# Normalised-activation buffer with two views, token-scale rows through TensorE for both norms, and small engine and task-order moves

A Trainium2 kernel in Tile, reviewed for correctness before it was run.

## The reference

~~~python
import jax
import jax.numpy as jnp
from jax import lax
import numpy as np
D_MODEL = 2048
BATCH = 1
SEQ = 256
DEPTH = 2
ML_HEADS = 4
ML_DIM = D_MODEL // 16
ML_WIDTH = ML_HEADS * ML_DIM
ML_CONV = 3
FORGET_BIAS_LO = 3.0
FORGET_BIAS_HI = 6.0
NEG_INIT = -1e30
RET_HEADS = 4
RET_QK = D_MODEL // 32
RET_V = D_MODEL // 16
RET_WIDTH = RET_HEADS * RET_V
RET_DECAY_BASE = 5.0
MLA_HEADS = 8
MLA_NOPE = D_MODEL // 16
ROPE_DIM = D_MODEL // 32
MLA_V = D_MODEL // 16
MLA_Q_RANK = D_MODEL // 4
MLA_KV_RANK = D_MODEL // 8
MLA_WIDTH = MLA_HEADS * MLA_V
MIX_WIDTH = ML_WIDTH + RET_WIDTH + MLA_WIDTH
IN_SIZES = (ML_WIDTH, ML_WIDTH, ML_WIDTH, ML_WIDTH, 4 * ML_HEADS,
            RET_HEADS * RET_QK, RET_HEADS * RET_QK, RET_WIDTH, RET_WIDTH,
            MLA_Q_RANK, MLA_KV_RANK, ROPE_DIM)
IN_WIDTH = sum(IN_SIZES)
D_FF = 4 * D_MODEL
CHUNK = 128
Q_BLOCK = 128
ROPE_THETA = 10000.0
EPS = 1e-6
kernel_name = 'hybrid_mlstm_retention_mla_encoder'
def _split_points():
    pts, acc = [], 0
    for s in IN_SIZES[:-1]:
        acc += s
        pts.append(acc)
    return pts
def _rms(x, g):
    xf = x.astype(jnp.float32)
    y = xf * lax.rsqrt(jnp.mean(xf * xf, axis=-1, keepdims=True) + EPS)
    return (y * g.astype(jnp.float32)).astype(x.dtype)
def _head_rms(h, g):
    B, S, H, d = h.shape
    hf = h.astype(jnp.float32)
    y = hf * lax.rsqrt(jnp.mean(hf * hf, axis=-1, keepdims=True) + EPS)
    return y.reshape(B, S, H * d) * g.astype(jnp.float32)
def _rope_tables(positions):
    half = ROPE_DIM // 2
    inv = ROPE_THETA ** (-jnp.arange(half, dtype=jnp.float32) / half)
    ang = positions.astype(jnp.float32)[..., None] * inv
    return jnp.cos(ang)[:, :, None, :], jnp.sin(ang)[:, :, None, :]
def _apply_rope(x, cos, sin):
    x1, x2 = jnp.split(x.astype(jnp.float32), 2, axis=-1)
    return jnp.concatenate([x1 * cos - x2 * sin, x2 * cos + x1 * sin], axis=-1).astype(x.dtype)
def _centred_conv(x, w):
    K = w.shape[0]
    pad = K // 2
    S = x.shape[1]
    xp = jnp.pad(x, ((0, 0), (pad, pad), (0, 0)))
    return sum(xp[:, j:j + S] * w[j] for j in range(K))
def _mlstm_chunkwise(q, k, v, log_i, log_f):
    B, H, S, d = q.shape
    nc = S // CHUNK
    qc = (q * d ** -0.5).reshape(B, H, nc, CHUNK, d)
    kc = k.reshape(B, H, nc, CHUNK, d)
    vc = v.reshape(B, H, nc, CHUNK, d)
    lic = log_i.reshape(B, H, nc, CHUNK)
    b = jnp.cumsum(log_f.reshape(B, H, nc, CHUNK), axis=-1)
    b_last = b[..., -1]
    w_end = b_last[..., None] - b + lic
    m_loc = jnp.max(w_end, axis=-1)
    e_end = jnp.exp(w_end - m_loc[..., None])
    c_loc = jnp.einsum('bhnld,bhnle,bhnl->bhnde', kc, vc, e_end)
    n_loc = jnp.einsum('bhnld,bhnl->bhnd', kc, e_end)
    def step(carry, inp):
        c, n, m = carry
        c_l, n_l, m_l, b_l = inp
        m_new = jnp.maximum(b_l + m, m_l)
        a = jnp.exp(b_l + m - m_new)
        g = jnp.exp(m_l - m_new)
        c_new = a[..., None, None] * c + g[..., None, None] * c_l
        n_new = a[..., None] * n + g[..., None] * n_l
        return (c_new, n_new, m_new), (c, n, m)
    init = (jnp.zeros((B, H, d, d), jnp.float32), jnp.zeros((B, H, d), jnp.float32),
            jnp.full((B, H), NEG_INIT, jnp.float32))
    xs = (jnp.moveaxis(c_loc, 2, 0), jnp.moveaxis(n_loc, 2, 0),
          jnp.moveaxis(m_loc, 2, 0), jnp.moveaxis(b_last, 2, 0))
    _, (c_st, n_st, m_st) = lax.scan(step, init, xs)
    c_st = jnp.moveaxis(c_st, 0, 2)
    n_st = jnp.moveaxis(n_st, 0, 2)
    m_st = jnp.moveaxis(m_st, 0, 2)
    mask = jnp.tril(jnp.ones((CHUNK, CHUNK), dtype=bool))
    d_log = jnp.where(mask, b[..., :, None] - b[..., None, :] + lic[..., None, :], -jnp.inf)
    inter_log = b + m_st[..., None]
    m_t = jnp.maximum(jnp.max(d_log, axis=-1), inter_log)
    w_intra = jnp.exp(d_log - m_t[..., None])
    w_inter = jnp.exp(inter_log - m_t)
    s = jnp.einsum('bhnld,bhnsd->bhnls', qc, kc) * w_intra
    num = (jnp.einsum('bhnls,bhnse->bhnle', s, vc)
           + w_inter[..., None] * jnp.einsum('bhnld,bhnde->bhnle', qc, c_st))
    den = jnp.sum(s, axis=-1) + w_inter * jnp.einsum('bhnld,bhnd->bhnl', qc, n_st)
    h = num / jnp.maximum(jnp.abs(den), jnp.exp(-m_t))[..., None]
    return h.reshape(B, H, S, d)
def _retention_chunkwise(q, k, v, log_gamma):
    B, H, S, dk = q.shape
    dv = v.shape[-1]
    nc = S // CHUNK
    qc = q.reshape(B, H, nc, CHUNK, dk)
    kc = k.reshape(B, H, nc, CHUNK, dk)
    vc = v.reshape(B, H, nc, CHUNK, dv)
    idx = jnp.arange(CHUNK, dtype=jnp.float32)
    diff = idx[:, None] - idx[None, :]
    lower = diff >= 0
    decay = jnp.where(lower[None], jnp.exp(jnp.where(lower, diff, 0.0)[None] * log_gamma[:, None, None]), 0.0)
    scores = jnp.einsum('bhnld,bhnsd->bhnls', qc, kc) * decay[None, :, None]
    y_intra = jnp.einsum('bhnls,bhnse->bhnle', scores, vc)
    zeta = jnp.exp((CHUNK - 1.0 - idx)[None, :] * log_gamma[:, None])
    r_loc = jnp.einsum('bhnld,bhnle,hl->bhnde', kc, vc, zeta)
    chunk_decay = jnp.exp(CHUNK * log_gamma)[None, :, None, None]
    def step(r, r_l):
        return chunk_decay * r + r_l, r
    _, r_start = lax.scan(step, jnp.zeros((B, H, dk, dv), jnp.float32), jnp.moveaxis(r_loc, 2, 0))
    r_start = jnp.moveaxis(r_start, 0, 2)
    inner = jnp.exp((idx + 1.0)[None, :] * log_gamma[:, None])
    y_inter = jnp.einsum('bhnld,bhnde->bhnle', qc, r_start) * inner[None, :, None, :, None]
    return (y_intra + y_inter).reshape(B, H, S, dv)
def _mlstm_group(q, k, v, o, gates, b_gates, w_conv, g_out):
    B, S, _ = q.shape
    qk = jax.nn.silu(_centred_conv(jnp.concatenate([q, k], axis=-1), w_conv))
    q, k = jnp.split(qk, 2, axis=-1)
    def to_heads(t):
        return t.astype(jnp.float32).reshape(B, S, ML_HEADS, ML_DIM).transpose(0, 2, 1, 3)
    qh, kh, vh = to_heads(q), to_heads(k), to_heads(v)
    gp = (gates + b_gates).astype(jnp.float32).reshape(B, S, 4, ML_HEADS).transpose(2, 0, 3, 1)
    i_fwd, f_fwd, i_bwd, f_bwd = gp[0], gp[1], gp[2], gp[3]
    def flip(t):
        return jnp.flip(t, axis=2)
    h_fwd = _mlstm_chunkwise(qh, kh, vh, i_fwd, jax.nn.log_sigmoid(f_fwd))
    h_bwd = flip(_mlstm_chunkwise(flip(qh), flip(kh), flip(vh), flip(i_bwd), jax.nn.log_sigmoid(flip(f_bwd))))
    h = (h_fwd + h_bwd).transpose(0, 2, 1, 3)
    return (jax.nn.sigmoid(o.astype(jnp.float32)) * _head_rms(h, g_out)).astype(v.dtype)
def _retention_group(q, k, v, g, cos, sin, g_out):
    B, S, _ = q.shape
    qh = _apply_rope(q.reshape(B, S, RET_HEADS, RET_QK), cos, sin).astype(jnp.float32).transpose(0, 2, 1, 3)
    kh = (_apply_rope(k.reshape(B, S, RET_HEADS, RET_QK), cos, sin).astype(jnp.float32)
          * RET_QK ** -0.5).transpose(0, 2, 1, 3)
    vh = v.astype(jnp.float32).reshape(B, S, RET_HEADS, RET_V).transpose(0, 2, 1, 3)
    log_gamma = jnp.log1p(-jnp.exp2(-RET_DECAY_BASE - jnp.arange(RET_HEADS, dtype=jnp.float32)))
    def flip(t):
        return jnp.flip(t, axis=2)
    y = (_retention_chunkwise(qh, kh, vh, log_gamma)
         + flip(_retention_chunkwise(flip(qh), flip(kh), flip(vh), log_gamma[::-1])))
    y = y.transpose(0, 2, 1, 3)
    return (jax.nn.silu(g.astype(jnp.float32)) * _head_rms(y, g_out)).astype(v.dtype)
def _mla_group(c_q, c_kv, k_rope, cos, sin, g_q_norm, w_q_up, g_kv_norm, w_kv_up):
    B, S, _ = c_q.shape
    q = (_rms(c_q, g_q_norm) @ w_q_up).reshape(B, S, MLA_HEADS, MLA_NOPE + ROPE_DIM)
    q = jnp.concatenate([q[..., :MLA_NOPE], _apply_rope(q[..., MLA_NOPE:], cos, sin)], axis=-1)
    kv = (_rms(c_kv, g_kv_norm) @ w_kv_up).reshape(B, S, MLA_HEADS, MLA_NOPE + MLA_V)
    k_nope, v = kv[..., :MLA_NOPE], kv[..., MLA_NOPE:]
    k_r = _apply_rope(k_rope[:, :, None, :], cos, sin)
    k = jnp.concatenate([k_nope, jnp.broadcast_to(k_r, (B, S, MLA_HEADS, ROPE_DIM))], axis=-1)
    scale = (MLA_NOPE + ROPE_DIM) ** -0.5
    nb = S // Q_BLOCK
    q_blocks = q.reshape(B, nb, Q_BLOCK, MLA_HEADS, MLA_NOPE + ROPE_DIM).transpose(1, 0, 2, 3, 4)
    def attend(qb):
        s = jnp.einsum('bqhd,bkhd->bhqk', qb, k).astype(jnp.float32) * scale
        p = jax.nn.softmax(s, axis=-1)
        return jnp.einsum('bhqk,bkhd->bqhd', p.astype(v.dtype), v)
    o = lax.map(attend, q_blocks)
    return o.transpose(1, 0, 2, 3, 4).reshape(B, S, MLA_WIDTH)
def _mixer(h, cos, sin, w_in, b_gates, w_conv, g_ml_out, g_ret_out, g_q_norm, w_q_up,
           g_kv_norm, w_kv_up, w_out):
    proj = h @ w_in
    (ml_q, ml_k, ml_v, ml_o, ml_gates, r_q, r_k, r_v, r_g,
     c_q, c_kv, k_rope) = jnp.split(proj, _split_points(), axis=-1)
    y_ml = _mlstm_group(ml_q, ml_k, ml_v, ml_o, ml_gates, b_gates, w_conv, g_ml_out)
    y_ret = _retention_group(r_q, r_k, r_v, r_g, cos, sin, g_ret_out)
    y_mla = _mla_group(c_q, c_kv, k_rope, cos, sin, g_q_norm, w_q_up, g_kv_norm, w_kv_up)
    y = jnp.concatenate([y_ml.astype(h.dtype), y_ret.astype(h.dtype), y_mla.astype(h.dtype)], axis=-1)
    return y @ w_out
def setup_inputs(seed: int = 0) -> dict:
    key = jax.random.key(seed)
    ks = jax.random.split(key, 20)
    def nrm(k, shape, scale):
        return jax.random.normal(k, shape, jnp.float32) * scale
    def gain(k, shape):
        return 1.0 + 0.02 * jax.random.normal(k, shape, jnp.float32)
    x = nrm(ks[0], (BATCH, SEQ, D_MODEL), 1.0)
    positions = (jax.random.randint(ks[1], (BATCH, 1), 0, 1024, dtype=jnp.int32)
                 + jnp.arange(SEQ, dtype=jnp.int32)[None, :]).astype(jnp.int32)
    forget = jnp.linspace(FORGET_BIAS_LO, FORGET_BIAS_HI, ML_HEADS, dtype=jnp.float32)
    zeros = jnp.zeros((ML_HEADS,), jnp.float32)
    b_gates = jnp.concatenate([zeros, forget, zeros, forget])[None, :] + nrm(ks[2], (DEPTH, 4 * ML_HEADS), 0.1)
    return {
        'x': x,
        'positions': positions,
        'g_mix': gain(ks[3], (DEPTH, D_MODEL)),
        'w_in': nrm(ks[4], (DEPTH, D_MODEL, IN_WIDTH), D_MODEL ** -0.5),
        'b_gates': b_gates,
        'w_conv': nrm(ks[5], (DEPTH, ML_CONV, 2 * ML_WIDTH), ML_CONV ** -0.5),
        'g_ml_out': gain(ks[6], (DEPTH, ML_WIDTH)),
        'g_ret_out': gain(ks[7], (DEPTH, RET_WIDTH)),
        'g_q_norm': gain(ks[8], (DEPTH, MLA_Q_RANK)),
        'w_q_up': nrm(ks[9], (DEPTH, MLA_Q_RANK, MLA_HEADS * (MLA_NOPE + ROPE_DIM)), MLA_Q_RANK ** -0.5),
        'g_kv_norm': gain(ks[10], (DEPTH, MLA_KV_RANK)),
        'w_kv_up': nrm(ks[11], (DEPTH, MLA_KV_RANK, MLA_HEADS * (MLA_NOPE + MLA_V)), MLA_KV_RANK ** -0.5),
        'w_out': nrm(ks[12], (DEPTH, MIX_WIDTH, D_MODEL), MIX_WIDTH ** -0.5),
        'g_ffn': gain(ks[13], (DEPTH, D_MODEL)),
        'w_ff1': nrm(ks[14], (DEPTH, D_MODEL, D_FF), D_MODEL ** -0.5),
        'w_ff2': nrm(ks[15], (DEPTH, D_FF, D_MODEL), D_FF ** -0.5),
        'g_final': gain(ks[16], (D_MODEL,)),
    }
def reference(x, positions, g_mix, w_in, b_gates, w_conv, g_ml_out, g_ret_out, g_q_norm, w_q_up,
              g_kv_norm, w_kv_up, w_out, g_ffn, w_ff1, w_ff2, g_final):
    cos, sin = _rope_tables(positions)
    for l in range(DEPTH):
        h = _rms(x, g_mix[l])
        x = x + _mixer(h, cos, sin, w_in[l], b_gates[l], w_conv[l], g_ml_out[l], g_ret_out[l],
                       g_q_norm[l], w_q_up[l], g_kv_norm[l], w_kv_up[l], w_out[l])
        u = _rms(x, g_ffn[l])
        x = x + jnp.square(jax.nn.relu(u @ w_ff1[l])) @ w_ff2[l]
    return _rms(x, g_final)
_drawn_inputs = setup_inputs
def setup_inputs(seed=0):
    import zlib
    import numpy as np
    out = dict(_drawn_inputs(seed))
    spreads = {}
    factors = {'g_mix': 2.853,
     'g_ml_out': 32.978,
     'g_ret_out': 7.621,
     'g_q_norm': 8.0,
     'g_kv_norm': 8.0,
     'g_final': 24.76,
     'g_ffn': 4.563}
    for name, (base, spread) in spreads.items():
        noise = np.random.default_rng([zlib.crc32(name.encode()), seed]).standard_normal(out[name].shape)
        drawn = base * np.exp(spread * noise) if base else spread * noise
        out[name] = jnp.asarray(drawn.astype(out[name].dtype))
    for name, factor in factors.items():
        out[name] = (out[name] * factor).astype(out[name].dtype)
    return out
~~~

## The kernel before

This version passed the check below.

Parts that the change does not touch are left out, as marked.

~~~python
import math
from contextlib import ExitStack
import numpy as np
import concourse.bass as bass
import concourse.tile as tile
from concourse import mybir
from concourse._compat import with_exitstack
F32 = mybir.dt.float32
F32R = mybir.dt.float32r
I32 = mybir.dt.int32
AF = mybir.ActivationFunctionType
ALU = mybir.AluOpType
AX = mybir.AxisListType
PSUM = bass.MemoryType.PSUM
P = 128
S = 256
D = 2048
DEPTH = 2
KT = D // P
IN_W = 4432
FF = 4 * D
NGRP = 8
CH = 1024
EPS = 1e-6
NEG = -1e30
ML_SCALE = 128 ** -0.5
MLA_SCALE = 192 ** -0.5
NRAW = 4
NHL = 4
C_MASK = 0
C_DEC = 256
C_SC = 768
C_FREQ = 784
C_W = 816
G_MIX, G_FFN, G_ML, G_RET, G_Q, G_KV, W_CONV, B_GATE, PAR_W = 0, 16, 32, 36, 40, 44, 46, 70, 86
SEVEN = (("b11", "b12"), (), ("b22",), (), (), ("b21",), ())
# ... lines 37 to 179 left out
class Stream:
# ... lines 181 to 193 left out
    def load(self, upto):
        while self.nload < min(upto, len(self.loads)):
            i = self.nload
            name, f = self.loads[i][0], self.sizes[i]
            if name in self.halves:
                if self.halves[name] == 2:
                    if name in self.held:
                        return
                    self.held[name] = self.big.tile([P, 2, CH], F32, name="s" + name,
# ... lines 203 to 206 left out
            else:
                if self.ring == self.used + NRAW:
                    return
                t = self.pool.tile([P, CH], F32, name=f"wraw{i}", tag="wraw", bufs=NRAW)
# ... lines 211 to 215 left out
    def source(self, i):
# ... lines 217 to 226 left out
        if p == 0:
            if h == 0:
                held["u"] = self.big.tile([P, 2, CH], F32, name="su", tag="big3")
# ... lines 230 to 239 left out
        src = held[{1: "u", 2: "u", 3: "b22", 4: "b12", 6: "u"}[p]][:, h, :]
        if p == 4 and h == 1:
            del held["b12"], held["b22"]
        return src
    def prep(self, upto):
        while self.nprep < min(upto, len(self.items)):
# ... lines 246 to 248 left out
            hi = self.pool.tile([P, CH], F32R, name=f"whi{i}", tag="whi", bufs=NHL)
            lo = self.pool.tile([P, CH], F32R, name=f"wlo{i}", tag="wlo", bufs=NHL)
# ... lines 251 to 260 left out
def encoder_kernel(ctx: ExitStack, tc: tile.TileContext, xin, posin, w, par, const, gfin, out, dump=None):
    nc = tc.nc
    plan = weight_plan()
    one = ctx.enter_context(tc.tile_pool(name="one", bufs=1))
    wp = ctx.enter_context(tc.tile_pool(name="wp", bufs=4))
    ap = ctx.enter_context(tc.tile_pool(name="ap", bufs=1))
    sp = ctx.enter_context(tc.tile_pool(name="sp", bufs=2))
    pm = ctx.enter_context(tc.tile_pool(name="pm", bufs=4, space=PSUM))
    pside = ctx.enter_context(tc.tile_pool(name="pside", bufs=4, space=PSUM))
    dp = ctx.enter_context(tc.tile_pool(name="dp", bufs=2, space=bass.MemoryType.DRAM))
    ctx.enter_context(tc.manual_schedule())
    V, A, T = nc.vector, nc.scalar, nc.tensor
    ws = Stream(nc, wp, ap, w, plan)
    cst = one.tile([P, C_W], F32, name="cst")
    head = one.tile([P, P + DEPTH * PAR_W], F32, name="head")
    pos = one.tile([P, 2], I32, name="pos")
    ss = one.tile([P, 2, 4], F32, name="ss")
    rs = one.tile([P, 2], F32, name="rs")
    one.tile([P, 40], F32, name="pad")
    xx = one.tile([P, 2, D], F32, name="xx")
    x = [xx[:, t, :] for t in range(2)]
    xT = one.tile([P, KT, 2, S], F32R, name="xT")
    cosf = one.tile([P, 2, 64], F32, name="cosf")
    sinf = one.tile([P, 2, 64], F32, name="sinf")
    krl = one.tile([P, S], F32R, name="krl")
    ident = head[:, :P]
    prm = head[:, P:].rearrange("p (l c) -> p l c", l=DEPTH)
    nc.sync.dma_start(out=head, in_=par)
    c0 = 0
    for i, cw in enumerate((256, 256, 512, 512, 512)):
        nc.sync.dma_start(out=xx[:, :, c0:c0 + cw],
                          in_=xin[:, c0:c0 + cw].rearrange("(t p) c -> p t c", p=P))
        c0 += cw
        ws.load(i + 1)
    nc.sync.dma_start(out=pos, in_=posin)
    nc.sync.dma_start(out=cst, in_=const)
    nc.gpsimd.memset(krl.bitcast(F32), 0.0)
    warm = sp.tile([P, 512], mybir.dt.bfloat16, name="warm", tag="junk", bufs=1)
    V.memset(warm, 0.0)
    wps = pm.tile([P, 512], F32, name="wps", tag="m")
    for _ in range(8):
        T.matmul(wps, lhsT=warm[:, :P], rhs=warm, start=True, stop=True)
    def bank(name):
        return pside.tile([P, 512], F32, name=name, tag="s")
    def sumsq(src, acc, width):
        junk = sp.tile([P, 512], mybir.dt.bfloat16, name="junk", tag="junk", bufs=1)
        A.activation(junk[:, :width], src, AF.Square, accum_out=acc)
    def rsqrt(dst, src, n, scale):
        nt = sp.tile([P, 3, n], F32, name="nt", tag=f"nt{n}", bufs=2 if n == 2 else 1)
# ... lines 310 to 319 left out
    def split(*items):
        for hi, lo, src, *g in items:
            A.activation(hi, src, AF.Copy, **({"scale": g[0]} if g else {}))
        for hi, lo, src, *g in items:
            if g:
                V.scalar_tensor_tensor(lo, src, g[0], hi.bitcast(F32), op0=ALU.mult, op1=ALU.subtract)
            else:
                V.tensor_tensor(lo, src, hi.bitcast(F32), op=ALU.subtract)
    def tr(dst, src, n=P):
        T.transpose(dst, src, ident[:n, :n])
    def mm(ps, lhsT, rhs, start=True, stop=True):
        T.matmul(ps, lhsT=lhsT, rhs=rhs, start=start, stop=stop)
    side = []
    now = [0.0]
    class Task:
        def __init__(self, gen, after, delay):
            self.gen, self.after, self.delay = gen, after, delay
            self.n, self.done, self.ready = 0, False, None
        def free(self):
            for d in self.after:
                d, n = d if isinstance(d, tuple) else (d, 1 << 30)
                if not d.done and d.n < n:
                    return False
            if self.ready is None:
                self.ready = now[0] + self.delay
            return True
        def step(self):
            try:
# ... lines 348 to 350 left out
            except StopIteration:
                self.done = True
                side.remove(self)
        def finish(self, n=1 << 30):
            for d in self.after:
                d, m = d if isinstance(d, tuple) else (d, 1 << 30)
                d.finish(m)
            while not self.done and self.n < n:
                self.step()
    def add(gen, after=(), delay=0.0):
        t = Task(gen, list(after), delay)
        side.append(t)
        return t
    def pump(us, most=2):
        now[0] += us
        for t in list(side):
            if most and t.free() and t.ready <= now[0]:
                t.step()
                most -= 1
# ... lines 370 to 372 left out
    def nat_steps(chunks, ps, lh, ll, base, first, last):
        n = sum(len(c[0]) for c in chunks)
        j = 0
        for kts, _, cw in chunks:
            hi, lo = ws.get(chunk_no[0])
            for i, k in enumerate(kts):
                whi, wlo = hi[:, i * cw:(i + 1) * cw], lo[:, i * cw:(i + 1) * cw]
                st, en = first and j == 0, last and j == n - 1
                ha, la = lh(k), ll(k)
                for t in range(2):
                    tk = slice(t * P, (t + 1) * P)
                    mm(ps[t][:, :cw], ha[:, tk], whi, st, False)
                    mm(ps[t][:, :cw], ha[:, tk], wlo, False, False)
                    mm(ps[t][:, :cw], la[:, tk], whi, False, en)
                j += 1
                pump(6 * cw / 2400)
            chunk_no[0] += 1
    def nat(chunks, lh, ll, evac):
        ps = [pm.tile([P, 512], F32, name="pm", tag="m") for _ in range(2)]
        nat_steps(chunks, ps, lh, ll, 0, True, True)
        evac(ps)
    def stat(chunks, kts, rh, rl, dst):
        for c in chunks:
            hi, lo = ws.get(chunk_no[0])
            for i, (t, k) in enumerate(c):
                whi, wlo = hi[:, i * P:(i + 1) * P], lo[:, i * P:(i + 1) * P]
                o = dst(t)
                ha, la = rh(k), rl(k)
                mm(o, whi, ha, k == kts[0], False)
                mm(o, whi, la, False, False)
                mm(o, wlo, ha, False, k == kts[-1])
                if i % 4 == 3:
                    pump(12 * 256 / 2400)
            chunk_no[0] += 1
    xt_task = {}
    def xboth(k):
        if k // 4 in xt_task:
            xt_task[k // 4].finish(1 + k % 4 // 2)
        return xT[:, k, :, :]
    def xh(k):
        return xboth(k)[:, 0, :]
    def xl(k):
        return xboth(k)[:, 1, :]
    def make_xT(b, g0, l, wait):
        for pr in range(2):
            ps = bank("xt")
            for j in range(2):
                k = 4 * b + 2 * pr + j
                for t in range(2):
                    tr(ps[:, j * S + t * P:j * S + (t + 1) * P], x[t][:, k * P:(k + 1) * P])
            k = 4 * b + 2 * pr
            split(*[(xT[:, k + j, 0, :], xT[:, k + j, 1, :], ps[:, j * S:(j + 1) * S],
                     prm[:, l, g0 + k + j:g0 + k + j + 1]) for j in range(2)])
            yield 0.8 if pr == 0 else wait
        for t in range(2):
            sumsq(x[t][:, b * 512:(b + 1) * 512], ss[:, t, b:b + 1], 512)
    def token_scale(rows_by_pe):
        tot = sp.tile([P, 2], F32, name="tot", tag="tot")
        V.tensor_reduce(tot, ss, axis=AX.X, op=ALU.add)
        yield from rsqrt(rs, tot, 2, 1.0 / D)
        if rows_by_pe:
            yield 1.0
            rsb = sp.tile([P, 2, P], F32, name="rsf", tag="rsb", bufs=1)
            ps = bank("rsf")
            for t in range(2):
                tr(ps[:, t * P:(t + 1) * P], rs[:, t:t + 1].broadcast_to([P, P]))
            V.tensor_copy(hflat(rsb), ps[:, :S])
            scale_rows.append(rsb)
            return
        rows = dp.tile([2, P], F32, name="rs_rows")
        rsb = sp.tile([P, 2, P], F32, name="rsb", tag="rsb", bufs=1)
        scale_rows.append(rsb)
        yield 2.4
        nc.scalar.dma_start(out=rows.rearrange("t p -> p t"), in_=rs)
        yield 8.0
        nc.scalar.dma_start(out=rsb, in_=rows.unsqueeze(0).broadcast_to([P, 2, P]))
    def new_xT(b, g0, l, rows_by_pe, wait=0.8):
        xt_task[b] = add(make_xT(b, g0, l, wait), [(xt_task[b - 1], 2)] if b else [])
        if b == 3:
            xt_last[:] = [add(token_scale(rows_by_pe), xt_task.values(), 1.2)]
    xt_last = []
    scale_rows = []
    def rope_tables():
        TWO_PI = 2 * math.pi
        pf = sp.tile([P, 2], F32, name="pf", tag="sqf", bufs=1)
        ang = sp.tile([P, 2, 32], F32, name="ang", tag="pT", bufs=1)
        kk = ap.tile([P, 2, 32], F32, name="kk", tag="kr")
        kh = sp.tile([P, 2, 32], F32, name="kh", tag="rp1", bufs=1)
        V.tensor_copy(pf, pos)
# ... lines 462 to 474 left out
        for _ in range(4):
            m, e = math.frexp(rem)
            q = math.ldexp(math.floor(m * 2 ** 11) / 2 ** 11, e)
            parts.append(q)
            rem -= q
        for q in parts:
# ... lines 481 to 492 left out
    def rope(dst, src, t, n):
        t1 = sp.tile([P, 512], F32, name="rp1", tag="rp1", bufs=1)[:, :n * 64]
        t2 = ap.tile([P, 512], F32, name="rp2", tag="sgx")[:, :n * 64]
        c = cosf[:, t, :].unsqueeze(1).broadcast_to([P, n, 64])
        s = sinf[:, t, :].unsqueeze(1).broadcast_to([P, n, 64])
        r3 = lambda a: a.rearrange("p (h c) -> p h c", c=64)
        dst = dst if len(dst.shape) == 3 else r3(dst)
        V.tensor_tensor(r3(t1), r3(src), c, op=ALU.mult)
        V.tensor_tensor(r3(t2), r3(src), s, op=ALU.mult)
        d4 = dst.rearrange("p h (i c) -> p h i c", i=2)
        a4, b4 = (a.rearrange("p (h i c) -> p h i c", i=2, c=32) for a in (t1, t2))
        V.tensor_tensor(d4[:, :, 0, :], a4[:, :, 0, :], b4[:, :, 1, :], op=ALU.add)
        V.tensor_tensor(d4[:, :, 1, :], a4[:, :, 1, :], b4[:, :, 0, :], op=ALU.add)
    def hflat(tl):
        return tl.rearrange("p a b -> p (a b)")
    def layer(l):
        g = prm[:, l, :]
        L = {}
        def ev_cq(ps):
            L["cq"] = ap.tile([P, 2, 512], F32, name="cq", tag="nat", bufs=2)
            L["sq"] = sp.tile([P, 2, 2], F32, name="sq", tag="sq", bufs=1)
            for t in range(2):
                A.activation(L["cq"][:, t, :], ps[t], AF.Copy, scale=rs[:, t:t + 1])
                sumsq(L["cq"][:, t, :], L["sq"][:, 0, t:t + 1], 512)
        def cq_task():
            cq = L["cq"]
            L["chi"] = ap.tile([P, 6, S], F32R, name="chi", tag="hhi", bufs=2)
            L["clo"] = ap.tile([P, 6, S], F32R, name="clo", tag="hlo", bufs=2)
            r = sp.tile([P, 2], F32, name="rcq", tag="rcq", bufs=1)
# ... lines 522 to 525 left out
            for pr in range(2):
                ps = bank("cqt")
                for j in range(2):
                    k = 2 * pr + j
                    for t in range(2):
                        tr(ps[:, j * S + t * P:j * S + (t + 1) * P], cq[:, t, k * P:(k + 1) * P])
                split(*[(L["chi"][:, k, :], L["clo"][:, k, :], ps[:, (k % 2) * S:(k % 2 + 1) * S],
                         g[:, G_Q + k:G_Q + k + 1]) for k in (2 * pr, 2 * pr + 1)])
                yield 1.5
        def ev_ckv(ps):
            L["ckv"] = ap.tile([P, 2, 512], F32, name="ckv", tag="nat", bufs=2)
            L["gt"] = sp.tile([P, 2, 16], F32, name="gt", tag="gt", bufs=1)
            for t in range(2):
                A.activation(L["ckv"][:, t, :320], ps[t][:, :320], AF.Copy, scale=rs[:, t:t + 1])
                V.scalar_tensor_tensor(L["gt"][:, t, :], ps[t][:, 320:336], rs[:, t:t + 1],
                                       g[:, B_GATE:B_GATE + 16], op0=ALU.mult, op1=ALU.add)
                sumsq(L["ckv"][:, t, :256], L["sq"][:, 1, t:t + 1], 256)
        def ckv_task():
            ckv = L["ckv"]
            r = sp.tile([P, 2], F32, name="rckv", tag="rckv", bufs=1)
# ... lines 546 to 548 left out
            yield 4.0
            ps = bank("ckvt")
            for k in range(2):
                for t in range(2):
                    tr(ps[:, k * S + t * P:k * S + (t + 1) * P], ckv[:, t, k * P:(k + 1) * P])
            split(*[(L["chi"][:, 4 + k, :], L["clo"][:, 4 + k, :], ps[:, k * S:(k + 1) * S],
                     g[:, G_KV + k:G_KV + k + 1]) for k in range(2)])
            yield 1.0
            kr = ap.tile([P, 2, P], F32, name="kr", tag="kr")
            krh = L["krh"] = ap.tile([P, S], F32R, name="krh", tag="krh")
# ... lines 559 to 561 left out
            yield 3.0
            ps = bank("krt")
            for t in range(2):
                tr(ps[:, t * P:(t + 1) * P], kr[:, t, :])
            A.activation(krh, ps[:, :S], AF.Copy)
            V.tensor_tensor(krl[0:64, :], ps[0:64, :S], krh[0:64, :].bitcast(F32), op=ALU.subtract)
        def qr_task():
            qr = L["qr"]
            qd = ap.tile([P, 2, 8, 2, 64], F32, name="qd", tag="hlo", bufs=2)
# ... lines 571 to 575 left out
            qrT = L["qrT"] = ap.tile([P, 8, S], F32R, name="qrT", tag="hhi", bufs=2)
            for pr in range(4):
                ps = bank("qrt")
                for j in range(2):
                    for t in range(2):
                        tr(ps[:, j * S + t * P:j * S + (t + 1) * P],
                           qd[:, t, 2 * pr + j, :, :].rearrange("p i c -> p (i c)"))
                o = hflat(qrT[:, 2 * pr:2 * pr + 2, :])
                A.activation(o, ps, AF.Copy)
                V.tensor_tensor(o[64:128, :], ps[64:128, :], o[64:128, :].bitcast(F32), op=ALU.subtract)
                yield 1.2
        def mla_head(h):
            qT, kT, qrT, krh, v = L["qT"], L["kT"], L["qrT"], L["krh"], L["v"]
            if h == 0:
                L["y1"] = (ap.tile([P, 8, S], F32R, name="yhi1", tag="hhi", bufs=2),
                           ap.tile([P, 8, S], F32R, name="ylo1", tag="hlo", bufs=2))
            yhi, ylo = L["y1"]
            ps = bank("sc")
            for t in range(2):
                tk = slice(t * P, (t + 1) * P)
                o = ps[:, t * S:(t + 1) * S]
                mm(o, qT[:, h, tk], kT[:, h, :], True, False)
                mm(o, qrT[:, h, tk], krh, False, False)
                mm(o, qrT[:, h, tk], krl, False, True)
            mx = sp.tile([P, 4], F32, name="mx", tag="mx")
            sm = sp.tile([P, 4], F32, name="sm", tag="sm")
# ... lines 602 to 604 left out
            pr = sp.tile([P, 2, S], F32, name="pr", tag="pr")
# ... lines 606 to 617 left out
            pT = sp.tile([P, 2, S], F32, name="pT", tag="pT", bufs=1)
# ... lines 619 to 624 left out
        def gate_task():
# ... lines 626 to 632 left out
            R = lambda n, w, tag: ap.tile([4, w], F32, name=n, tag=tag)
# ... lines 634 to 643 left out
            yield 1.2
            ln = rows[:, 0:512]
            A.activation(ln, u, AF.Ln)
            V.scalar_tensor_tensor(u, u, -1.0, e, op0=ALU.add, op1=ALU.subtract)
# ... lines 648 to 667 left out
            sc = sp.tile([4, 4], F32, name="gsc", tag="gsc", bufs=1)
            mloc, mnew = sc[:, 0:2], sc[:, 2:4]
            ene, wend = rows[:, 0:512], rows[:, 512:768]
            V.tensor_tensor(mloc, b[:, 127:385:257], m[:, 127:385:257], op=ALU.add)
            V.scalar_tensor_tensor(mnew, b[:, 127:385:257], NEG, mloc, op0=ALU.add, op1=ALU.max)
# ... lines 673 to 681 left out
            L["Mx"] = dp.tile([4, 512], F32, name="mx_rows")
# ... lines 683 to 685 left out
            yield 3.7
            ps = bank("gcol")
            for i in range(4):
                tr(ps[:, 4 * i:4 * i + 4], c[:, i * P:(i + 1) * P], 4)
                tr(ps[:, 16 + 4 * i:20 + 4 * i], ene[:, i * P:(i + 1) * P], 4)
            for d in range(2):
                tr(ps[:, 32 + 4 * d:36 + 4 * d], wend[:, d * P:(d + 1) * P], 4)
            L["col"] = sp.tile([P, 40], F32, name="col", tag="col", bufs=1)
            V.tensor_copy(L["col"], ps[:, :40])
        def ev_qk(i, pr, ps):
            if "mt" not in L:
                L["mt"] = ap.tile([P, 2, 4, S], F32, name="mt", tag="hlo", bufs=2)
            V.tensor_tensor(L["mt"][:, i, 2 * pr:2 * pr + 2, :], ps.rearrange("p (a b) -> p a b", a=2),
                            hflat(scale_rows[-1]).unsqueeze(1).broadcast_to([P, 2, S]), op=ALU.mult)
        def conv_task(i):
            xt = L["mt"][:, i]
            o = ap.tile([P, 4, S], F32, name="mqk", tag=f"mqk{i}")
# ... lines 703 to 712 left out
            for j in range(2):
                sg = ap.tile([P, 512], F32, name="sg", tag="sgx")
                o2 = hflat(o[:, 2 * j:2 * j + 2, :])
                A.activation(sg, o2, AF.Sigmoid)
                yield 1.2
                V.scalar_tensor_tensor(o2, o2, ML_SCALE if i == 0 else 1.0, sg, op0=ALU.mult, op1=ALU.mult)
        def ev_mlv(ps):
            finish(gat)
            v = ap.tile([P, 1088], F32, name="mlv", tag="mlv")[:, :1032].rearrange("p (a b c) -> p a b c", a=2, b=4)
            L["mlv"] = v
            V.memset(v[:, :, :, 128:129].rearrange("p a b c -> p (a b c)"), 1.0)
            for t in range(2):
                A.activation(v[:, t, :, 0:128], ps[t].rearrange("p (h c) -> p h c", h=4), AF.Copy,
                             scale=rs[:, t:t + 1])
        def ml_head(h):
            qT, kT, v, col, mx = L["mT", 0], L["mT", 1], L["mlv"], L["col"], L["Mx"]
            if "hy" not in L:
                L["hy"] = ap.tile([P, 2, 2, 4, P], F32, name="hy", tag="big1")
                L["hs"] = sp.tile([P, 2, 4], F32, name="hs", tag="hs", bufs=1)
            hb, hs = L["hy"][:, 0], L["hs"]
            wt = sp.tile([P, 768], F32, name="wt", tag="pr")
            nc.scalar.dma_start(out=wt[:, :512], in_=mx[h:h + 1, :].broadcast_to([P, 512]))
            yield 4.0
            for i, j, d in ((4, 2, 1), (5, 1, 0), (0, 0, 0), (3, 3, 1)):
# ... lines 737 to 741 left out
            yield 1.2
            ps = bank("st")
            for t in range(2):
                mm(ps[:, t * S:(t + 1) * S], kT[:, h, t * P:(t + 1) * P], qT[:, h, :], True, True)
            yield 1.2
            V.tensor_tensor(wt[:, :512], wt[:, :512], ps, op=ALU.mult)
# ... lines 748 to 751 left out
            for d, terms in enumerate((((0, 0, 0), (1, 0, 1), (1, 1, 5)), ((0, 0, 4), (0, 1, 2), (1, 1, 3)))):
                pn.append(bank("num"))
                for j, (l_, s_, i) in enumerate(terms):
                    mm(pn[d][:, l_ * 129:(l_ + 1) * 129], wt[:, i * P:(i + 1) * P], v[:, s_, h, :],
                       j == 0 or terms[j - 1][0] != l_, j == 2 or terms[j + 1][0] != l_)
                yield 1.2
            dn = sp.tile([P, 8], F32, name="dn", tag="dn")
# ... lines 759 to 771 left out
        def ev_gate(name, silu):
            def ev(ps):
                o = ap.tile([P, 2, 512], F32, name=name, tag="nat", bufs=2)
                L[name] = o
                for t in range(2):
                    A.activation(o[:, t, :], ps[t], AF.Sigmoid, scale=rs[:, t:t + 1])
                    if silu:
                        V.scalar_tensor_tensor(o[:, t, :], ps[t], rs[:, t:t + 1], o[:, t, :],
                                               op0=ALU.mult, op1=ALU.mult)
            return ev
        def y0():
            if "y0" not in L:
                L["y0"] = (ap.tile([P, 8, S], F32R, name="yhi0", tag="hhi", bufs=2),
                           ap.tile([P, 8, S], F32R, name="ylo0", tag="hlo", bufs=2))
            return L["y0"]
        def head_out(src, stat_, gate, k0, g0):
            yhi, ylo = y0()
            r = sp.tile([P, 2, 4], F32, name="hr", tag="hr", bufs=1)
# ... lines 790 to 796 left out
            for pr in range(2):
                ps = bank("ht")
                for j in range(2):
                    h = 2 * pr + j
                    for t in range(2):
                        tr(ps[:, j * S + t * P:j * S + (t + 1) * P], src[:, t, h, :])
                split(*[(yhi[:, k0 + h, :], ylo[:, k0 + h, :], ps[:, (h % 2) * S:(h % 2 + 1) * S],
                         g[:, g0 + h:g0 + h + 1]) for h in (2 * pr, 2 * pr + 1)])
                yield 1.2
        def ev_rqk(ps):
            L["rqk"] = ap.tile([P, 2, 512], F32, name="rqk", tag="rqk")
            for t in range(2):
                A.activation(L["rqk"][:, t, :], ps[t], AF.Copy, scale=rs[:, t:t + 1])
        def rqk_task():
            for t in range(2):
                rope(L["rqk"][:, t, :], L["rqk"][:, t, :], t, 8)
                yield 2.5
        def ev_rv(ps):
            L["rv"] = ap.tile([P, 2, 512], F32, name="rv", tag="rv")
            for t in range(2):
                A.activation(L["rv"][:, t, :], ps[t], AF.Copy, scale=rs[:, t:t + 1])
        def ret_task():
            rqk, v = L["rqk"], L["rv"]
            big = ap.tile([P, 3, 512], F32, name="rsc", tag="big3")
            sc, rT = big[:, 0:2, :], big[:, 2, :].rearrange("p (a b) -> p a b", a=2)
            qz = ap.tile([P, 2, 4, S], F32, name="rq", tag="big2")
# ... lines 823 to 844 left out
            R = ap.tile([P, 2, 2, P], F32, name="rR", tag="sgx")
# ... lines 846 to 858 left out
            L["ys"] = sp.tile([P, 2, 4], F32, name="ys", tag="ys", bufs=1)
        def ret_head(h):
# ... lines 861 to 866 left out
            sd = sp.tile([P, 2, P], F32, name="sd", tag="pT", bufs=1)
# ... lines 868 to 889 left out
        L["qT"] = ap.tile([P, 8, S], F32, name="qT", tag="big1")
        L["kT"] = ap.tile([P, 8, S], F32, name="kT", tag="big2")
        L["v"] = ap.tile([P, 2, 1024], F32, name="v", tag="big3")
        for h in range(0, 8, 4):
            ps = [pm.tile([P, 512], F32, name="pm", tag="m") for _ in range(2)]
            stat(take(), [0, 1], chi(4), clo(4),
                 lambda t: ps[(t - h) // 2][:, (t - h) % 2 * S:((t - h) % 2 + 1) * S])
            for j in range(2):
                A.activation(hflat(L["kT"][:, h + 2 * j:h + 2 * j + 2, :]), ps[j], AF.Copy)
        for b in range(2):
            def ev_v(ps):
# ... lines 901 to 903 left out
        for h in range(0, 8, 2):
            ps = pm.tile([P, 512], F32, name="pm", tag="m")
            stat(take(), [0, 1, 2, 3], chi(0), clo(0), lambda t: ps[:, (t - h) * S:(t - h + 1) * S])
            A.activation(hflat(L["qT"][:, h:h + 2, :]), ps, AF.Copy)
        def ev_qr(ps):
            L["qr"] = ap.tile([P, 2, 512], F32, name="qr", tag="nat", bufs=2)
# ... lines 910 to 914 left out
        for h in range(8):
            dep = [qrt, ckt] if h == 0 else [(heads[-1], 2)] + heads[-2:-1]
            heads.append(add(mla_head(h), dep, 1.2))
        rqt = add(rqk_task(), heads[:1], 1.0)
        cv = []
        for i in range(2):
            chunks = take()
            pss = []
            for pr in range(2):
                ps = pm.tile([P, 512], F32, name="pm", tag="m")
                stat(chunks[4 * pr:4 * pr + 4], list(range(16)), xh, xl,
                     lambda t: ps[:, t % 2 * S:(t % 2 + 1) * S])
                pss.append(ps)
            finish(qrt)
            for pr in range(2):
                ev_qk(i, pr, pss[pr])
            cv.append(add(conv_task(i), [rqt, gat] + cv, 2.0))
        nat(take(), xh, xl, ev_mlv)
        mlh = []
        for h in range(4):
            dep = [cv[1], gat, heads[-1]] if h == 0 else [(mlh[-1], 3)] + [(t, 7) for t in mlh[-2:-1]]
            mlh.append(add(ml_head(h), dep, 2.0))
        nat(take(), xh, xl, ev_rv)
        ret = add(ret_task(), [rqt, cv[1], heads[-1]], 2.0)
        reth = []
        for h in range(4):
            reth.append(add(ret_head(h), [ret, (mlh[0], 2)] + reth[-1:]))
        def ev_so(ps):
            ev_gate("so", False)(ps)
        nat(take(), xh, xl, ev_so)
        mlo = add(late(lambda: head_out(L["hy"][:, 0], L["hs"], L["so"], 0, G_ML)), [mlh[-1]], 2.0)
        nat(take(), xh, xl, ev_gate("sg_r", True))
        reto = add(late(lambda: head_out(L["hy"][:, 1], L["ys"], L["sg_r"], 4, G_RET)), [mlo, reth[-1]], 2.0)
        def yh(k):
# ... lines 949 to 955 left out
                for t in range(2):
                    V.tensor_tensor(x[t][:, xs], ps[t], x[t][:, xs], op=ALU.add)
            return ev
        pss = [[pm.tile([P, 512], F32, name="pm", tag="m") for _ in range(2)] for _ in range(2)]
        for b in range(2):
            nat_steps(take(), pss[b], yh, yl, 0, True, False)
        for b in range(2):
            nat_steps(take(), pss[b], yh, yl, 0, False, True)
            ev_x(b)(pss[b])
            new_xT(b, G_FFN, l, True)
        for b in range(2, 4):
            nat(take(), yh, yl, ev_x(b))
            new_xT(b, G_FFN, l, True)
        hts, qs, fs, evs = {}, {}, {}, {}
        def ff_evac(f, ps):
            gi, i = divmod(f, 8)
            if i == 0:
                hts[gi] = (ap.tile([P, 8, S], F32R, name="hhi", tag="hhi", bufs=2),
                           ap.tile([P, 8, S], F32R, name="hlo", tag="hlo", bufs=2))
            if i % 4 == 0:
                qs[gi, i // 4] = ap.tile([P, 4, S], F32, name="fq", tag="nat", bufs=2)
            hh, hl = hts[gi]
            q = qs[gi, i // 4][:, i % 4, :]
            r = sp.tile([P, S], F32, name="fr", tag="pr")
            u = sp.tile([P, S], F32, name="fu", tag="pT", bufs=1)
# ... lines 981 to 983 left out
            if f == 0:
                finish(xt_last[-1])
            V.scalar_tensor_tensor(u, r, 0.0, hflat(scale_rows[-1]), op0=ALU.max, op1=ALU.mult)
            yield 1.0
            A.activation(q, u, AF.Square)
# ... lines 989 to 992 left out
        def ff_sums(gi, j):
            if j == 0:
                fs[gi] = [[ap.tile([P, 2, 4, P], F32R, name=f"s{n}{i}", tag=tag) for n, tag in (("hi", th), ("lo", tl))]
# ... lines 996 to 998 left out
            s = ap.tile([P, 4, 2, P], F32, name="fsum", tag="g_eu")
# ... lines 1000 to 1008 left out
        def ff_tile(ps, chunk, first, last):
            hi, lo = ws.get(chunk_no[0])
            for j, (_, k) in enumerate(chunk):
                whi, wlo = hi[:, j * P:(j + 1) * P], lo[:, j * P:(j + 1) * P]
                both = xboth(k)
                end = last and j == len(chunk) - 1
                if end:
                    mm(ps[:, :S], wlo, both[:, 0, :], False, False)
                mm(ps, whi, hflat(both), first and j == 0, end)
                if not end:
                    mm(ps[:, :S], wlo, both[:, 0, :], False, False)
                if j % 4 == 3:
                    pump(12 * 256 / 2400)
            chunk_no[0] += 1
        def ff1(f):
            ps = bank("f")
            for half, chunk in enumerate(take()):
                ff_tile(ps, chunk, half == 0, half == 1)
            new_evac(f, ps)
        pa = {}
        def product(gi, i):
            hh, hl = hts[gi]
            acc = i in (0, 2, 4, 6)
            if i in (0, 1):
                pa[i] = bank("pa" if i == 0 else "pd")
            elif i == 5:
                pa[1] = bank("pe")
            ps = pa[0 if acc else 1]
            raw = {0: (0, 0), 5: (1, 0), 6: (1, 1)}
# ... lines 1038 to 1042 left out
            for c in take():
                whi, wlo = ws.get(chunk_no[0])
                for e in range(2):
# ... lines 1046 to 1052 left out
                    wh, wl = whi[:, e * 512:(e + 1) * 512], wlo[:, e * 512:(e + 1) * 512]
                    st = i in (0, 1, 5) and kp == 0
                    T.matmul(ps, lhsT=ha, rhs=wh, start=st, stop=False, skip_group_check=True)
                    T.matmul(ps, lhsT=ha, rhs=wl, start=False, stop=False, skip_group_check=True)
                    T.matmul(ps, lhsT=la, rhs=wh, start=False, stop=kp == 3, skip_group_check=True)
                    pump(3 * 512 / 2400)
                chunk_no[0] += 1
# ... lines 1060 to 1064 left out
        def hk(gi, part):
# ... lines 1066 to 1068 left out
            return get
        ps = [bank("f") for i in range(2)]
        for half in range(2):
            for t in range(2):
# ... lines 1073 to 1082 left out
        for gi in range(NGRP - 1):
            more = gi + 1 < NGRP - 1
            for i in range(8):
                ff1((gi + 1) * 8 + i)
                if i < 7:
                    product(gi, i)
                if not keep:
                    keep += [[pm.tile([P, 512], F32, name="pk", tag="m") for _ in range(2)] for _ in range(2)]
                nat_steps(take(), keep[i // 4], hk(gi, 0), hk(gi, 1), 0, gi == 0 and i % 4 == 0,
                          i == 7 and not more and l == DEPTH - 1)
                if more and i == 4:
                    sums[gi + 1, 0] = add(ff_sums(gi + 1, 0), [evs[(gi + 1) * 8 + 3]])
            if more:
                sums[gi + 1, 1] = add(ff_sums(gi + 1, 1), [evs[(gi + 1) * 8 + 7], sums[gi + 1, 0]])
        if l == DEPTH - 1:
            ev_x(3)(keep[1])
        gi = NGRP - 1
        lh, ll = hk(gi, 0), hk(gi, 1)
        for b in range(4):
            if l == DEPTH - 1 and b == 3:
                last_block(take(), lh, ll)
                return
            ps = keep[b - 2] if b >= 2 else [bank("pb") for t in range(2)]
            nat_steps(take(), ps, lh, ll, 0, b < 2, True)
            ev_x(b)(ps)
            if l + 1 < DEPTH:
                new_xT(b, G_MIX, l + 1, False)
            else:
                add(final_part(b))
    def late(f):
        yield from f()
    fin = {}
    def final_part(b):
        if b == 0:
            fin["g"] = ap.tile([P, D], F32, name="gf", tag="big1")
            nc.scalar.dma_start(out=fin["g"], in_=gfin)
# ... lines 1119 to 1125 left out
    def last_block(chunks, lh, ll):
# ... lines 1127 to 1131 left out
        sq = sp.tile([P, 2, 5], F32, name="sqf", tag="sqf", bufs=1)
        for t in range(2):
            tot, v, root = sq[:, t, 2:3], sq[:, t, 3:4], sq[:, t, 4:5]
            tk = slice(t * P, (t + 1) * P)
            for hf in range(2):
                cs = slice(hf * 256, hf * 256 + 256)
                xs = slice(1536 + hf * 256, 1792 + hf * 256)
                ps = pm.tile([P, 512], F32, name="pm", tag="m")[:, :256]
                for k, whi, wlo in parts:
                    st, en = k == parts[0][0], k == parts[-1][0]
                    mm(ps, lh(k)[:, tk], whi[:, cs], st, False)
                    mm(ps, lh(k)[:, tk], wlo[:, cs], False, False)
                    mm(ps, ll(k)[:, tk], whi[:, cs], False, en)
                    pump(3 * 256 / 2400)
                V.tensor_tensor(x[t][:, xs], ps, x[t][:, xs], op=ALU.add)
# ... lines 1147 to 1150 left out
                else:
# ... lines 1152 to 1155 left out
                    V.scalar_tensor_tensor(v, sq[:, t, 1:2], 1.0 / D, tot, op0=ALU.mult, op1=ALU.add)
            r = rs[:, t:t + 1]
            V.reciprocal(r, root)
            V.tensor_tensor(tot, r, r, op=ALU.mult)
# ... lines 1160 to 1163 left out
                xs = x[t][:, b * 512:(b + 1) * 512]
                if b == 1:
                    V.tensor_scalar(xs, xs, r, None, op0=ALU.mult)
                elif b == 3:
                    V.scalar_tensor_tensor(xs, xs, r, fin["g"][:, 1536:], op0=ALU.mult, op1=ALU.mult)
                else:
                    A.activation(xs, xs, AF.Copy, scale=r)
                nc.sync.dma_start(out=out[tok, b * 512:(b + 1) * 512], in_=xs)
    for b in range(4):
        new_xT(b, G_MIX, 0, False, 5.0)
    ws.prep(1)
    xt_task[0].finish(1)
    tables = [add(rope_tables(), [xt_task[3]])]
    for l in range(DEPTH):
        layer(l)
def device_arrays(inputs):
    return {
        "x": np.ascontiguousarray(np.asarray(inputs["x"]).reshape(S, D)),
        "pos": np.ascontiguousarray(np.asarray(inputs["positions"]).reshape(2, P).T),
        "w": lay_out_weights(inputs),
        "par": lay_out_params(inputs),
        "const": constants(),
        "gfin": np.ascontiguousarray(np.broadcast_to(np.asarray(inputs["g_final"])[None, :], (P, D))),
    }
def kernel(**inputs):
    import concourse.bacc as _bacc
    from concourse.bass_utils import run_bass_kernel_spmd as _run
    nc = _bacc.Bacc("TRN2", target_bir_lowering=False, num_devices=1)
    arrays, args = {}, []
    for name, a in device_arrays(inputs).items():
        arrays[f"in_{name}_dram"] = a
        args.append(nc.dram_tensor(f"in_{name}_dram", a.shape, mybir.dt.from_np(a.dtype),
                                   kind="ExternalInput").ap())
    args.append(nc.dram_tensor("out_0_dram", (S, D), F32, kind="ExternalOutput").ap())
# ... lines 1198 to 1202 left out
~~~

## The change

The change makes the token-scale rows with two TensorE transposes for the mixer norm as well as the feed-forward norm, which drops the DRAM round trip and its waits. The transposed activations move into one slightly longer buffer that is addressed through two views 8 elements apart, one for the mixer and one for the feed-forward half, and the resident tiles are reordered while the total size is kept. The ones column of the mLSTM values is filled on GpSimd in place of VectorE. The first half of the Strassen-like operand sums is queued one feed-forward tile later.

~~~diff
--- before.py
+++ after.py
@@ -272,15 +272,17 @@
     V, A, T = nc.vector, nc.scalar, nc.tensor
     ws = Stream(nc, wp, ap, w, plan)
     cst = one.tile([P, C_W], F32, name="cst")
     head = one.tile([P, P + DEPTH * PAR_W], F32, name="head")
+    xx = one.tile([P, 2, D], F32, name="xx")
+    x = [xx[:, t, :] for t in range(2)]
+    xbuf = one.tile([P, KT * 2 * S + 16], F32R, name="xT")
+    views = [xbuf[:, o:o + KT * 2 * S].rearrange("p (k a s) -> p k a s", k=KT, a=2) for o in (0, 8)]
+    view = [0]
     pos = one.tile([P, 2], I32, name="pos")
     ss = one.tile([P, 2, 4], F32, name="ss")
     rs = one.tile([P, 2], F32, name="rs")
-    one.tile([P, 40], F32, name="pad")
-    xx = one.tile([P, 2, D], F32, name="xx")
-    x = [xx[:, t, :] for t in range(2)]
-    xT = one.tile([P, KT, 2, S], F32R, name="xT")
+    one.tile([P, 24], F32, name="pad")
     cosf = one.tile([P, 2, 64], F32, name="cosf")
     sinf = one.tile([P, 2, 64], F32, name="sinf")
     krl = one.tile([P, S], F32R, name="krl")
     ident = head[:, :P]
@@ -407,14 +409,15 @@
     xt_task = {}
     def xboth(k):
         if k // 4 in xt_task:
             xt_task[k // 4].finish(1 + k % 4 // 2)
-        return xT[:, k, :, :]
+        return views[view[0]][:, k, :, :]
     def xh(k):
         return xboth(k)[:, 0, :]
     def xl(k):
         return xboth(k)[:, 1, :]
     def make_xT(b, g0, l, wait):
+        xT = views[1 if g0 == G_FFN else 0]
         for pr in range(2):
             ps = bank("xt")
             for j in range(2):
                 k = 4 * b + 2 * pr + j
@@ -425,32 +428,23 @@
                      prm[:, l, g0 + k + j:g0 + k + j + 1]) for j in range(2)])
             yield 0.8 if pr == 0 else wait
         for t in range(2):
             sumsq(x[t][:, b * 512:(b + 1) * 512], ss[:, t, b:b + 1], 512)
-    def token_scale(rows_by_pe):
+    def token_scale():
         tot = sp.tile([P, 2], F32, name="tot", tag="tot")
         V.tensor_reduce(tot, ss, axis=AX.X, op=ALU.add)
         yield from rsqrt(rs, tot, 2, 1.0 / D)
-        if rows_by_pe:
-            yield 1.0
-            rsb = sp.tile([P, 2, P], F32, name="rsf", tag="rsb", bufs=1)
-            ps = bank("rsf")
-            for t in range(2):
-                tr(ps[:, t * P:(t + 1) * P], rs[:, t:t + 1].broadcast_to([P, P]))
-            V.tensor_copy(hflat(rsb), ps[:, :S])
-            scale_rows.append(rsb)
-            return
-        rows = dp.tile([2, P], F32, name="rs_rows")
+        yield 1.0
         rsb = sp.tile([P, 2, P], F32, name="rsb", tag="rsb", bufs=1)
+        ps = bank("rsb")
+        for t in range(2):
+            tr(ps[:, t * P:(t + 1) * P], rs[:, t:t + 1].broadcast_to([P, P]))
+        V.tensor_copy(hflat(rsb), ps[:, :S])
         scale_rows.append(rsb)
-        yield 2.4
-        nc.scalar.dma_start(out=rows.rearrange("t p -> p t"), in_=rs)
-        yield 8.0
-        nc.scalar.dma_start(out=rsb, in_=rows.unsqueeze(0).broadcast_to([P, 2, P]))
-    def new_xT(b, g0, l, rows_by_pe, wait=0.8):
+    def new_xT(b, g0, l, wait=0.8):
         xt_task[b] = add(make_xT(b, g0, l, wait), [(xt_task[b - 1], 2)] if b else [])
         if b == 3:
-            xt_last[:] = [add(token_scale(rows_by_pe), xt_task.values(), 1.2)]
+            xt_last[:] = [add(token_scale(), xt_task.values(), 1.2)]
     xt_last = []
     scale_rows = []
     def rope_tables():
         TWO_PI = 2 * math.pi
@@ -507,8 +501,9 @@
         return tl.rearrange("p a b -> p (a b)")
     def layer(l):
         g = prm[:, l, :]
         L = {}
+        view[0] = 0
         def ev_cq(ps):
             L["cq"] = ap.tile([P, 2, 512], F32, name="cq", tag="nat", bufs=2)
             L["sq"] = sp.tile([P, 2, 2], F32, name="sq", tag="sq", bufs=1)
             for t in range(2):
@@ -719,9 +714,9 @@
         def ev_mlv(ps):
             finish(gat)
             v = ap.tile([P, 1088], F32, name="mlv", tag="mlv")[:, :1032].rearrange("p (a b c) -> p a b c", a=2, b=4)
             L["mlv"] = v
-            V.memset(v[:, :, :, 128:129].rearrange("p a b c -> p (a b c)"), 1.0)
+            nc.gpsimd.memset(v[:, :, :, 128:129].rearrange("p a b c -> p (a b c)"), 1.0)
             for t in range(2):
                 A.activation(v[:, t, :, 0:128], ps[t].rearrange("p (h c) -> p h c", h=4), AF.Copy,
                              scale=rs[:, t:t + 1])
         def ml_head(h):
@@ -961,12 +956,13 @@
             nat_steps(take(), pss[b], yh, yl, 0, True, False)
         for b in range(2):
             nat_steps(take(), pss[b], yh, yl, 0, False, True)
             ev_x(b)(pss[b])
-            new_xT(b, G_FFN, l, True)
+            new_xT(b, G_FFN, l)
         for b in range(2, 4):
             nat(take(), yh, yl, ev_x(b))
-            new_xT(b, G_FFN, l, True)
+            new_xT(b, G_FFN, l)
+        view[0] = 1
         hts, qs, fs, evs = {}, {}, {}, {}
         def ff_evac(f, ps):
             gi, i = divmod(f, 8)
             if i == 0:
@@ -1089,9 +1085,9 @@
                 if not keep:
                     keep += [[pm.tile([P, 512], F32, name="pk", tag="m") for _ in range(2)] for _ in range(2)]
                 nat_steps(take(), keep[i // 4], hk(gi, 0), hk(gi, 1), 0, gi == 0 and i % 4 == 0,
                           i == 7 and not more and l == DEPTH - 1)
-                if more and i == 4:
+                if more and i == 5:
                     sums[gi + 1, 0] = add(ff_sums(gi + 1, 0), [evs[(gi + 1) * 8 + 3]])
             if more:
                 sums[gi + 1, 1] = add(ff_sums(gi + 1, 1), [evs[(gi + 1) * 8 + 7], sums[gi + 1, 0]])
         if l == DEPTH - 1:
@@ -1105,9 +1101,9 @@
             ps = keep[b - 2] if b >= 2 else [bank("pb") for t in range(2)]
             nat_steps(take(), ps, lh, ll, 0, b < 2, True)
             ev_x(b)(ps)
             if l + 1 < DEPTH:
-                new_xT(b, G_MIX, l + 1, False)
+                new_xT(b, G_MIX, l + 1)
             else:
                 add(final_part(b))
     def late(f):
         yield from f()
@@ -1169,9 +1165,9 @@
                 else:
                     A.activation(xs, xs, AF.Copy, scale=r)
                 nc.sync.dma_start(out=out[tok, b * 512:(b + 1) * 512], in_=xs)
     for b in range(4):
-        new_xT(b, G_MIX, 0, False, 5.0)
+        new_xT(b, G_MIX, 0, 5.0)
     ws.prep(1)
     xt_task[0].finish(1)
     tables = [add(rope_tables(), [xt_task[3]])]
     for l in range(DEPTH):
~~~

## The check

The check is the build for the chip, then a run in the instruction-level simulator with its race detector on. The run must end, and the outputs must be finite and agree with the reference within bounds. The ways it can end:

A. it passes
B. a data race: two accesses to the same memory (SBUF, PSUM or DRAM) that nothing orders, a PSUM bank conflict among them
C. a semaphore race: a wait that different increments can meet, or an increment or clear that is not ordered with a wait and can change what the wait sees
D. deadlock or hang: instructions wait on each other for ever, whether the build finds the cycle, the simulator stops, or the run times out
E. NaN or inf turns up in an output or on the way
F. wrong values: finite, but they differ from the reference by more than the check allows
G. a read of memory that was never written or still holds another tile's data, or an access out of bounds
H. the build refuses the kernel: no space, an operand or instruction that the hardware rules do not allow, or a check of the builder such as low-precision accumulation
I. the chip stops the program with an error

## The review, before the run

**Two overlapping views of `xbuf`.** This is the riskiest part. The offsets are 0 and 8, each view is 16·2·256 = 8192 elements, and the buffer holds 8208. The second view therefore ends at 8200, in bounds. The views share almost every byte, so both must never be live together.
- Mixer to feed-forward: the last reads through `xh`/`xl` are the `ev_rv`, `ev_so` and `sg_r` projections. `new_xT(b, G_FFN, l)` is added only after `ev_x(b)` of the output projection, which reads `yh`/`yl`. All view-0 reads are emitted earlier.
- Feed-forward to next mixer: the loop `for gi in range(NGRP - 1)` issues the remaining `ff1` tiles, up to tile 63. `new_xT(b, G_MIX, l + 1)` comes in the final block loop, which reads only `hk`.
- A view-1 block spills 8 elements into the next view-0 block, and that block is dead at both hand-overs. Both views are slices of one tile, so Tile sees the partial overlap and orders the ACT and VectorE writes after the PE reads.

**Which view is used.** `make_xT` fixes its view from `g0` (`G_MIX` 0, `G_FFN` 16), so a task pumped late still writes the right one. Readers use `view[0]`, set to 0 at layer start and to 1 before any `ff_tile`. `xboth` is called at emission, so no reader holds a stale index. Before each read, `xt_task[k // 4].finish(1 + k % 4 // 2)` forces the pair that holds k.

**Shape and alignment.** The shift is 32 bytes, a multiple of the 4-byte element. Slicing then rearranging gives the same `[P, KT, 2, S]` access, and `hflat(both)` is still 512 contiguous columns.

**SBUF space.** `xbuf` grows by 64 bytes per partition and `pad` shrinks by 64 (40 to 24 floats). The total is unchanged.

**`token_scale`.** The path kept is the one that already ran for the feed-forward norm.
- `rs` is complete at the first yield after `rsqrt`, the same step count as in the DMA version. A partial finish for `rs` would still get it.
- `scale_rows.append` now falls one step later, 1.0 µs on. Its mixer reader, `ev_qk`, comes after the cq, ckv, KV, V and Q work, many pumps later.
- `rsb` has `bufs=1`. The feed-forward copy is last read by `ff_evac`, which is done before the last group's blocks can use `hts`. The mixer copy is last read by `ev_qk`.

**PSUM slots.** The mixer path now takes a `pside` bank, allocated and evacuated in a single step. When it runs, `keep` is in `pm` and the `pb` banks have been read by `ev_x`. Attention heads, which may hold banks across yields, start later. Four banks suffice.

**GpSimd memset.** It writes columns 128 + 129·i of the `mlv` tile, and ACT writes the other 128 of each group. The bytes are disjoint, and PE's 129-column read depends on both writers. The tile is in SBUF, so the PSUM page of the Trainium skill, which bars GpSimd from PSUM, does not apply. `finish(gat)` still precedes the slot's reuse.

**`ff_sums` at `i == 5`.** Moving it later cannot hurt the previous group's sums, because products 5 and 6 use raw operands (`raw` lists 0, 5, 6).
- The danger is lateness. `qs` has two slots, so the reads of `qs[gi+1, 0]`, if `ff_sums` makes them, must precede the first write of `qs[gi+2, 0]`.
- Each tile gives about 5.1 + 2.6 + 2.6 µs of pumping in about ten pumps. Tiles 6 and 7 leave about 20 µs and up to forty task steps.
- The task sits ahead of the later evacuations in `side`. The bodies of `ff_sums` and `new_evac` are not shown, so this margin deserves the least trust.

**Leftover names.** All four `new_xT` calls drop the flag. `xT` survives only inside `make_xT` in the visible code. A hidden use elsewhere would stop the build.

**Numerics.** fp32 transposes replace a DMA copy of the same values, and the other arithmetic is unchanged.

Chances: A 86, B 3, C 1, D 4, E 1, F 2, G 1, H 2, I 0.

Forecast: A

## The result

The version passed the check. It also gave the right result on a Trainium2 chip.

## Which parts matter

Each of these was run through the same check:

- the change without its part at lines 511 to 723 (from `def ev_cq(ps):`) of the kernel before: gave wrong values ("output 0 (1, 256, 2048): relative error 5.076e-01 (under 2e-2 is asked for); farthest at (0, 245, 853): 94.17298126220703 for 32.40632247924805")

## Why

**The view index is what keeps the numbers right, and a run decides it.** `make_xT` picks where it writes from its own argument: `xT = views[1 if g0 == G_FFN else 0]`. Readers go through `return views[view[0]][:, k, :, :]`, and `view[0]` is evaluated when the instruction is emitted. After the first mixer, which the initial `view = [0]` serves, writer and reader agree only because of two assignments: `view[0] = 0` at the top of `layer`, and `view[0] = 1` after the last `new_xT(b, G_FFN, l)`.

The run without lines 511 to 723 drops the first assignment and puts `V.memset` back. It gave relative error 5.076e-01. Layer 0 is unaffected there, because `view = [0]` starts at 0.

After layer 0 the index stays 1, while the mixer's activations for layer 1 are written in view 0. Every read is then 8 elements late:
- For s below 248, column s returns the value of token s + 8. The evacuation still scales it by the row of token s.
- For s from 248, the read crosses from the high half into the low half, or from the low half into the next k.
- The last 8 elements, 8192 to 8199, still hold layer 0's feed-forward data, so nothing is unwritten and the result is finite.

The same run also restored the VectorE memset. The kernel before used that memset and passed, so the missing reset is the explanation. A run with only the reset removed was not run.

**The two views share bytes, so their lifetimes must not cross.** View-0 reads end with the projections that use `xh, xl`. View-1 writes start with `new_xT(b, G_FFN, l)`, emitted after `ev_x(b)(pss[b])`. View-1 reads end in `for gi in range(NGRP - 1):`, which reaches `ff1` tile 63. View-0 writes for the next layer come in the later block loop, which reads through `hk`. Both views are slices of the single tile `xbuf`, and the race detector was on and reported nothing. Queuing the next mixer's `new_xT` while an `ff1` remained would overwrite activations still wanted (not run).

**Bounds and space.** The second view ends at 8 + 8192 = 8200 of 8208 elements. The buffer grew by 16 floats and `pad` shrank from 40 to 24. A buffer without the extra elements would put the end of view 1 outside it (not run).

**Scale rows through TensorE.** `bank("rsb")`, the two `tr` calls and `V.tensor_copy(hflat(rsb), ps[:, :S])` stand in one step with no yield between. The bank's reader is therefore emitted before any later request for a bank.

`scale_rows.append(rsb)` follows that copy. `ev_qk` takes `scale_rows[-1]`, so in layer 1 an unfinished `token_scale` would hand it the feed-forward entry. The shown lines order this only by task progress. The passing run shows that it held.

**GpSimd memset.** It writes column 128 of each 129-column group and `A.activation(v[:, t, :, 0:128], ...)` writes the rest, so the bytes are disjoint. The tile is in SBUF. `finish(gat)` still stands before the allocation.

**Later `ff_sums`.** It is queued after trip i = 5, and trips 6 and 7 follow before the next group's first evacuation. The pass shows this is early enough.

**Not settled.** Parts of the bodies of `ff_sums`, `ff_evac` and `hk` are left out, so the margin for i = 5 cannot be counted. No run separates the memset, the scale rows or the `ff_sums` move.

## On a chip

For this version the question is closed as far as one result goes, since it is stated to have given the right result on a Trainium2 chip. In general a simulator pass is not a run on a chip. PSUM bank collisions, which the Trainium skill's PSUM page says can return wrong data, near the edge of the overlap even without an error, are listed among the races that the check looks for. Nothing shown says how many chip runs were made.

## The review in hindsight

The forecast was right. The deciding step was pairing writer and reader: "`make_xT` fixes its view from `g0`" against "Readers use `view[0]`, set to 0 at layer start and to 1 before any `ff_tile`." The run without the layer-start reset shows that this was the line the result hangs on. The review put the views first in its order of risk, but did not work out what a missing reset would do in layer 1.

Two places were closed more loosely than they read. The `ff_sums` margin counts "about ten pumps" for each of tiles 6 and 7 and "about 20 µs". The code has `if i < 7:` before `product(gi, i)`, so tile 7 has no product, and with the review's own figures the two tiles give nearer 18 µs. The pumps of the next group's first `ff1`, about 5.1 µs, also come before its `new_evac`, so the whole window is nearer 23 µs and the slip did not overstate it. The review did mark this place as least trusted.

The `scale_rows` order rested on "many pumps later". That is a distance and not a line that forces completion, and in layer 1 a late task would have given `ev_qk` the previous entry without any error. The review should have named that outcome, even though it did not occur.

## What to carry to other kernels

When one buffer is read through an index that changes by phase, list every writer and reader with the index each one uses, and follow it into the second trip of the outer loop. Here a missing reset leaves the first trip right and shifts the second trip's mixer reads by 8 elements, which gives finite wrong values and not a refused read. For overlapping views, check also that the last read of one is emitted before the first write of the other, and that the shifted view ends inside the allocation.
